# A change to a kernel

A Trainium2 kernel in Tile. Each change is traced through the code before it is run; then its result is given, and at the end why.

## The inputs

From the reference program:

~~~python
D_MODEL = 1024
BATCH = 1
SEQ = 2048
DEPTH = 1
CHUNK = 64
Q_BLOCK = 128
EPS = 1e-6
NEG = -1e30
A_HEADS = 6
A_NOPE = 64
A_ROPE = 32
A_V = 64
A_Q_RANK = 384
A_KV_RANK = 256
A_WIDTH = A_HEADS * A_V
ROPE_THETA = 10000.0
B_HEADS = 5
B_HD = 64
B_WIDTH = B_HEADS * B_HD
B_LEFT_CHUNKS = 8
B_BAND = (B_LEFT_CHUNKS + 1) * CHUNK
REL_CLIP = 128
C_HEADS = 5
C_HD = 64
C_WIDTH = C_HEADS * C_HD
FORGET_BIAS_INIT = 2.0
D_MIX = A_WIDTH + B_WIDTH + C_WIDTH
IN_SIZES = (A_Q_RANK, A_KV_RANK, A_ROPE, A_WIDTH,
            B_WIDTH, B_WIDTH, B_WIDTH, B_WIDTH,
            C_WIDTH, C_WIDTH, C_WIDTH, C_HEADS, C_WIDTH)
N_IN = (A_Q_RANK + A_KV_RANK + A_ROPE + A_WIDTH + 4 * B_WIDTH + 4 * C_WIDTH + C_HEADS)
kernel_name = "hybrid_mla_chunkband_fox_encoder"
_drawn_inputs = setup_inputs
def setup_inputs(seed: int = 0) -> dict:
    key = jax.random.key(seed)
    ks = jax.random.split(key, 16)
    f32 = jnp.float32
    x = jax.random.normal(ks[0], (BATCH, SEQ, D_MODEL), f32)
    c = jax.random.normal(ks[1], (BATCH, D_MODEL), f32)
    start = jax.random.randint(ks[2], (BATCH, 1), 0, 64, dtype=jnp.int32) * CHUNK
    positions = (start + jnp.arange(SEQ, dtype=jnp.int32)[None, :]).astype(jnp.int32)
    w_ada = jax.random.normal(ks[3], (DEPTH, D_MODEL, 3 * D_MODEL), f32) * D_MODEL ** -0.5
    b_ada = jax.random.normal(ks[4], (DEPTH, 3 * D_MODEL), f32) * 0.02
    norm_g = 1.0 + 0.02 * jax.random.normal(ks[5], (DEPTH, D_MODEL), f32)
    w_in = jax.random.normal(ks[6], (DEPTH, D_MODEL, N_IN), f32) * D_MODEL ** -0.5
    a_q_norm_g = 1.0 + 0.02 * jax.random.normal(ks[7], (DEPTH, A_Q_RANK), f32)
    a_w_uq = jax.random.normal(ks[8], (DEPTH, A_Q_RANK, A_HEADS * (A_NOPE + A_ROPE)), f32) * A_Q_RANK ** -0.5
    a_kv_norm_g = 1.0 + 0.02 * jax.random.normal(ks[9], (DEPTH, A_KV_RANK), f32)
    a_w_ukv = jax.random.normal(ks[10], (DEPTH, A_KV_RANK, A_HEADS * (A_NOPE + A_V)), f32) * A_KV_RANK ** -0.5
    b_rel_bias = 0.2 * jax.random.normal(ks[11], (DEPTH, B_HEADS, 2 * REL_CLIP + 1), f32)
    c_forget_b = FORGET_BIAS_INIT + 0.1 * jax.random.normal(ks[12], (DEPTH, C_HEADS), f32)
    w_out = jax.random.normal(ks[13], (DEPTH, D_MIX, D_MODEL), f32) * D_MIX ** -0.5
    final_g = 1.0 + 0.02 * jax.random.normal(ks[14], (D_MODEL,), f32)
    return {"x": x, "c": c, "positions": positions, "w_ada": w_ada, "b_ada": b_ada,
            "norm_g": norm_g, "w_in": w_in, "a_q_norm_g": a_q_norm_g, "a_w_uq": a_w_uq,
            "a_kv_norm_g": a_kv_norm_g, "a_w_ukv": a_w_ukv, "b_rel_bias": b_rel_bias,
            "c_forget_b": c_forget_b, "w_out": w_out, "final_g": final_g}
def setup_inputs(seed=0):
    import zlib
    import numpy as np
    out = dict(_drawn_inputs(seed))
    spreads = {}
    factors = {'b_ada': 3.2,
     'norm_g': 5.762,
     'a_q_norm_g': 8.0,
     'a_kv_norm_g': 8.0,
     'b_rel_bias': 7.492,
     'c_forget_b': 5.321,
     'final_g': 2.899}
    for name, (base, spread) in spreads.items():
        noise = np.random.default_rng([zlib.crc32(name.encode()), seed]).standard_normal(out[name].shape)
        drawn = base * np.exp(spread * noise) if base else spread * noise
        out[name] = __import__('jax').numpy.asarray(drawn.astype(out[name].dtype))
    for name, factor in factors.items():
        out[name] = (out[name] * factor).astype(out[name].dtype)
    return out
~~~

## The kernel

This version passes the check below. Parts that the changes do not touch are left out, as marked.

~~~python
import math
from contextlib import ExitStack
import concourse.bass as bass
import concourse.tile as tile
from concourse import mybir
from concourse._compat import with_exitstack
F32 = mybir.dt.float32
F32R = mybir.dt.float32r
BF16 = mybir.dt.bfloat16
I32 = mybir.dt.int32
AF = mybir.ActivationFunctionType
ALU = mybir.AluOpType
# ... lines 13 to 16 left out
D = 1024
NT = S // 128
HT = 1024
# ... lines 20 to 25 left out
O_BQ, O_BK, O_BV, O_BG = 1056, 1376, 1696, 2016
O_CQQ, O_CK, O_CV, O_CF, O_CG = 2336, 2656, 2976, 3296, 3301
def _groups():
    g = [("L0", list(range(0, 384))), ("L1", list(range(384, 672)))]
    g.append(("VB", list(range(O_BV, O_BV + 320))))
    g.append(("VC", list(range(O_CV, O_CV + 326))))
    for h in range(BH):
        g.append((f"QB{h}", list(range(O_BQ + 64 * h, O_BQ + 64 * h + 64)) + list(range(O_BK + 64 * h, O_BK + 64 * h + 64))))
    for h in range(CH):
        g.append((f"QC{h}", list(range(O_CQQ + 64 * h, O_CQQ + 64 * h + 64)) + list(range(O_CK + 64 * h, O_CK + 64 * h + 64))))
    for i in range(3):
        g.append((f"GA{i}", list(range(O_AG + 128 * i, O_AG + 128 * i + 128))))
    gates = list(range(O_BG, O_BG + 320)) + list(range(O_CG, O_CG + 320))
    for i in range(5):
        g.append((f"G{i}", gates[128 * i:128 * i + 128]))
# ... lines 41 to 49 left out
def kernel_body(ctx: ExitStack, tc: tile.TileContext, a: dict, out: bass.AP):
    nc = tc.nc
    V, A, G, T = nc.vector, nc.scalar, nc.gpsimd, nc.tensor
    dma = nc.sync.dma_start
    const = ctx.enter_context(tc.tile_pool(name="const", bufs=1))
    small = ctx.enter_context(tc.tile_pool(name="small", bufs=4))
    big = ctx.enter_context(tc.tile_pool(name="big", bufs=1))
# ... lines 57 to 59 left out
    def pst(tag, bufs=2):
        return ps.tile([128, 512], F32, tag=tag, name=tag, bufs=bufs)
    def opool(name, bufs=2, side="left"):
# ... lines 63 to 67 left out
    def load_const(name, shape, dt=F32):
        t = const.tile(shape, dt, name="c_" + name)
        dma(out=t, in_=a[name])
# ... lines 71 to 84 left out
    def rotary(pool):
# ... lines 86 to 92 left out
        for e in (9, 21):
            q = math.floor(rest * 2.0 ** e) / 2.0 ** e
            parts.append(q)
            rest -= q
        parts.append(rest)
# ... lines 98 to 104 left out
        V.tensor_tensor(nl, n, nh, op=ALU.subtract)
# ... lines 106 to 114 left out
        V.tensor_tensor(cr, cr, red, op=ALU.add)
        for src, dst in ((red, sin_t), (cr, cos_t)):
            V.tensor_scalar(src, src, PI, -PI, op0=ALU.min, op1=ALU.max)
            A.activation(dst, src, AF.Sin)
    th = const.tile([128, 8], F32, name="th0")
    A.activation(th, c_sb, AF.Tanh, scale=0.5)
    V.scalar_tensor_tensor(th, in0=th, scalar=1.0, in1=c_sb, op0=ALU.add, op1=ALU.mult)
    V.tensor_scalar(cact, th, 0.5, 0.0, op0=ALU.mult, op1=ALU.add)
    def rsqrt(v, n, nm, r=None):
        y = col(nm + "y", n)
        G.tensor_tensor(y, v, mhalf[:, 0:n], op=ALU.pow)
        t = col(nm + "t", n)
        G.tensor_tensor(t, y, y, op=ALU.mult)
        G.tensor_tensor(t, t, v, op=ALU.mult)
        G.tensor_scalar(t, t, -0.5, 1.5, op0=ALU.mult, op1=ALU.add)
        r = col(nm + "r", n) if r is None else r
        G.tensor_tensor(r, y, t, op=ALU.mult)
        return r
    def evac_split(dst_hi, dst_lo, src, scale=None):
        if scale is None:
            A.activation(dst_hi, src, AF.Copy)
            V.tensor_tensor(dst_lo, src, dst_hi.bitcast(F32), op=ALU.subtract)
        else:
            A.activation(dst_hi, src, AF.Copy, scale=scale)
            V.scalar_tensor_tensor(dst_lo, in0=src, scalar=scale, in1=dst_hi.bitcast(F32), op0=ALU.mult, op1=ALU.subtract)
    def load_x(i, xt):
        dma(out=xt, in_=a["x"][128 * i:128 * i + 128, :])
        return xt
    def x_norm(xt, sq, r):
        ss, vv = col("xss"), col("xvv")
        A.activation(sq, xt, AF.Square, accum_out=ss)
        G.tensor_scalar(vv, ss, 1.0 / D, EPS, op0=ALU.mult, op1=ALU.add)
        rsqrt(vv, 1, "xr", r)
    def h_units(hT, x_of, xn_of, tmp_of, ptag, norms=None):
        pairs = []
        for p2 in range(4):
            xns = []
            def norm(j, p2=p2, xns=xns):
# ... lines 153 to 160 left out
                xns.append(xn)
            def turn(k, p2=p2, xns=xns, box={}):
# ... lines 163 to 169 left out
                A.activation(tmp, tp, AF.Identity, scale=sc1[:, k:k + 1], bias=shf[:, k:k + 1])
# ... lines 171 to 173 left out
                (V, G)[k % 2].tensor_tensor(h[:, 1, k, 256 * p2:256 * p2 + 256], tmp, hi.bitcast(F32), op=ALU.subtract)
            pairs.append([lambda j=j, f=norm: f(j) for j in range(2)] + [lambda k=k, f=turn: f(k) for k in range(8)])
# ... lines 176 to 185 left out
    with opool("ada", 2, "right") as pool:
        mod = pst("mx")
        for c in range(2):
            acc = pool.tile([128, D], F32, tag="acc", name="acc")
            if c == 1:
# ... lines 191 to 193 left out
                dma(out=posi, in_=a["positions"])
                dma(out=inv, in_=a["inv_freq"].to_broadcast([128, 16]))
                rotary(pool)
            for k in range(8):
                wa = pool.tile([128, D], F32, tag="wa", name="wa", bufs=8)
                dma(out=wa, in_=a["w_ada"][128 * k:128 * k + 128, D * c:D * c + D])
# ... lines 200 to 209 left out
        V.scalar_tensor_tensor(sc1, in0=sc1, scalar=1.0, in1=ng, op0=ALU.add, op1=ALU.mult)
# ... lines 211 to 217 left out
    V.tensor_scalar(mt, tri, 1.0, BIG, op0=ALU.subtract, op1=ALU.mult)
    sel = const.tile([128, 4, 128], F32R, name="sel")
    raw = wr()
    dma(out=raw[:, 0:512], in_=a["sel"])
    V.tensor_copy(sel.rearrange("p j t -> p (j t)"), raw[:, 0:512])
    mpads = [const.tile([128, 128], F32R, name=f"mpad{i}") for i in range(2)]
    for t in mpads:
        G.memset(t.bitcast(F32), 0.0)
    def late_constants():
        tp = pst("mx")
        T.transpose(tp[:, 0:128], tri, ident)
        V.tensor_scalar(mtt, tp[:, 0:128], 1.0, BIG, op0=ALU.subtract, op1=ALU.mult)
    fbias = const.tile([128, CH], F32, name="fbias")
    dma(out=fbias, in_=a["c_forget_b"].to_broadcast([128, CH]))
    norms = const.tile([128, 8], F32, name="norms")
    latg = const.tile([128, 5], F32, name="latg")
    dma(out=latg[:, 0:3], in_=a["a_q_norm_g"])
    dma(out=latg[:, 3:5], in_=a["a_kv_norm_g"])
# ... lines 236 to 238 left out
    d_k = {(g, h, b): dr.tile([128, 512], F32R, name=f"dk{g}{h}{b}")
           for g, n, bs in (("B", BH, (1,)), ("C", CH, (0, 1))) for h in range(n) for b in bs}
# ... lines 241 to 249 left out
    def small_loads():
        for n in ("ek_a", "eq_a", "ek_b", "eq_b", "ek_c", "eq_c"):
            ext[n] = dr.tile(list(a[n].shape), F32R, name="d_" + n)
            dma(out=ext[n].bitcast(F32), in_=a[n])
        for h in range(BH):
            dma(out=d_e[h], in_=a["rel_e"][h:h + 1, :].to_broadcast([128, 384]))
            dma(out=d_er[h], in_=a["rel_er"][h:h + 1, :].to_broadcast([128, 384]))
    def dcopy(out, in_):
        dma(out=out.bitcast(F32), in_=in_.bitcast(F32))
    carry = const.tile([128, CH], F32, name="carry")
    V.memset(carry, 0.0)
    def gate_row(pool):
        box = {}
        def part(k):
            wa = wr()
            dma(out=wa, in_=a["w_ada"][128 * k:128 * k + 128, 2048:3072])
# ... lines 266 to 275 left out
    def gate_sum(pool, acc):
        bg = pool.tile([1, D], F32, tag="xn", name="bg", bufs=3)
        dma(out=bg, in_=a["b_gate"])
# ... lines 279 to 282 left out
        V.tensor_scalar(bg, bg, 0.5, 0.0, op0=ALU.mult, op1=ALU.add)
        dma(out=d_gate, in_=bg)
    def load_w(pool, grp, nm, bufs, eng):
# ... lines 286 to 288 left out
        for c in range(0, 8 * n, 1024):
            m = min(1024, 8 * n - c)
            raw = wr()
            dma(out=raw[:, 0:m], in_=a["w_in"][:, o + c:o + c + m])
            A.activation(hi[:, c:c + m], raw[:, 0:m], AF.Copy)
            eng.tensor_tensor(lo[:, c:c + m], raw[:, 0:m], hi[:, c:c + m].bitcast(F32), op=ALU.subtract)
        return [t.rearrange("p (k n) -> p k n", k=8) for t in (hi, lo)]
    def mm3_units(dst, terms):
        n = len(terms)
        def one(i):
            lh, ll, rh, rl = terms[i]
            T.matmul(dst, lhsT=lh, rhs=rh, start=i == 0, stop=False)
            T.matmul(dst, lhsT=lh, rhs=rl, start=False, stop=False)
            T.matmul(dst, lhsT=ll, rhs=rh, start=False, stop=i == n - 1)
        return [lambda i=i: one(i) for i in range(n)]
    def mm3(dst, terms):
        for u in mm3_units(dst, terms):
# ... lines 306 to 328 left out
    def store_v(pool, p, heads, first_parity, dst, t):
        vt = pool.tile([128, 6, 128], F32R, tag="vst", name="vst", bufs=2)
        src = p[:, 0:64 * heads].rearrange("p (h d) -> p h d", d=64)
        for par in range(2):
            s0 = (par + first_parity) % 2
            hs = src[:, s0::2, :]
            hi = vt[:, s0:heads:2, 64 * par:64 * par + 64]
            lo = vt[:, s0:heads:2, 64 - 64 * par:128 - 64 * par]
            evac_split(hi, lo, hs)
        dcopy(dst[:, :, t, :].rearrange("h p d -> p h d"), vt[:, 0:heads, :])
    class Spread:
        def __init__(self, units):
            self.units, self.at = units, 0
        def upto(self, share):
            n = len(self.units) if share >= 1 else int(len(self.units) * max(share, 0.0))
            while self.at < n:
                self.units[self.at]()
                self.at += 1
    def stage_lv(half, hT, wt_pool, h_pairs, h_done, first):
        wt = {}
        wt["L0"] = load_w(wt_pool, "L0", "wb", 1, V)
        with opool("lat", 1, "right") as lpool:
# ... lines 351 to 358 left out
            with opool("tmp", 2, "right") as pool:
                rest = latents(half, hT, wt, wt_pool, pool, lath, latl, h_pairs)
            h_done()
            with opool("upw", 1) as pool:
                return values(half, hT, wt, wt_pool, pool, lath, latl, rest, first)
    def latents(half, hT, wt, wt_pool, pool, lath, latl, h_pairs):
# ... lines 365 to 372 left out
        def norm(t, s, n):
            zl, ss = zls[t], ssq[t]
            vv = col("lvv")
            G.tensor_scalar(vv, ss[:, s:s + 1], 1.0 / n, EPS, op0=ALU.mult, op1=ALU.add)
# ... lines 377 to 385 left out
        def lat_kv(t):
# ... lines 387 to 391 left out
            ci, si = cos_t[:, half * 8 + t, :], sin_t[:, half * 8 + t, :]
# ... lines 393 to 398 left out
            V.tensor_tensor(kper[:, 0:16], t1[:, 0, :], t1[:, 1, :], op=ALU.subtract)
# ... lines 400 to 406 left out
        def turn_kpe(b):
# ... lines 408 to 412 left out
            V.tensor_tensor(kp[32:64, :], tp[0:32, :], kp[0:32, :].bitcast(F32), op=ALU.subtract)
            dcopy(d_kpe[half * 2 + b].rearrange("c r t -> (c r) t"), kp)
# ... lines 415 to 420 left out
        def run(steps, other=()):
            o = Spread(list(other))
            for i, u in enumerate(steps):
                u()
                o.upto((i + 1) / len(steps))
# ... lines 426 to 436 left out
        if half == 0:
            late_constants()
        run(turns(1))
    def forget_gate(half, work):
        box = {}
        fl, neg, ab, n, pe, s1, fw = [work[:, 40 * i:40 * i + 40] for i in range(7)]
        sums, fr = work[:, 0:80], work[:, 280:440]
        def chain():
# ... lines 445 to 458 left out
            V.tensor_scalar(ni.bitcast(I32), n, 127.0, -8388608.0, op0=ALU.subtract, op1=ALU.mult)
# ... lines 460 to 470 left out
            V.scalar_tensor_tensor(box["lf"], in0=q, scalar=-2.0, in1=neg, op0=ALU.mult, op1=ALU.subtract)
        def add_up():
# ... lines 473 to 485 left out
            V.tensor_tensor(frv[:, :, :, 1], f8, frf[:, :, :, 0], op=ALU.subtract)
            V.tensor_scalar(frv[:, :, :, 2], frf[:, :, :, 0], -1.0, 0.0, op0=ALU.mult, op1=ALU.add)
            V.tensor_scalar(frv[:, :, :, 3], frf[:, :, :, 1], -1.0, 0.0, op0=ALU.mult, op1=ALU.add)
        def rows(b, pool):
# ... lines 490 to 494 left out
            dcopy(d_f[half * 2 + b], frow)
        return fl, chain, add_up, rows
    def values(half, hT, wt, wt_pool, pool, lath, latl, rest, first):
        wt["VB"] = load_w(wt_pool, "VB", "wb", 1, V)
        fl, chain, add_up, rows = forget_gate(half, pool.tile([128, 440], F32, name="work", bufs=1))
        def val_c(t):
            p = proj_tok(hT, wt["VC"], t, 326)
            V.tensor_tensor(fl[:, 5 * t:5 * t + 5], p[:, 320:325], fbias, op=ALU.add)
            store_v(pool, p, 5, 1, d_vc[half * 2 + t // 4], t % 4)
        def val_b(t):
            p = proj_tok(hT, wt["VB"], t, 320)
            store_v(pool, p, 5, 0, d_vb[half * 2 + t // 4], t % 4)
        def wsplit(src, shape, nm):
# ... lines 508 to 512 left out
            for c in range(0, n, 1024):
                m = min(1024, n - c)
                raw = wr()
                dma(out=raw[:, 0:m], in_=src[:, c:c + m])
                A.activation(hi[:, c:c + m], raw[:, 0:m], AF.Copy)
                G.tensor_tensor(lo[:, c:c + m], raw[:, 0:m], hi[:, c:c + m].bitcast(F32), op=ALU.subtract)
# ... lines 519 to 533 left out
        w_first = load_w(wt_pool, first, "wb", 1, V)
        qst = wt_pool.tile([128, 6, 512], F32R, tag="wahi", name="qst", bufs=1)
        qps = wt_pool.tile([128, 2304], F32, tag="walo", name="qps", bufs=1)
        box = {"st": 0}
# ... lines 538 to 540 left out
        for b in range(2):
            gb = half * 2 + b
            bs = slice(512 * b, 512 * b + 512)
            def positionless(i, w, ks, dst):
# ... lines 545 to 549 left out
                for e in range(2):
                    dcopy(dst[2 * i + e, gb][:, 0:64, :].rearrange("c r t -> r c t"), st[64 * e:64 * e + 64])
            qpt = [qps[:, 192 * t:192 * t + 192] for t in range(4)]
            def rotate(t):
# ... lines 554 to 566 left out
                G.tensor_tensor(qp[:, :, 0, :], tt[:, 0], tt[:, 1], op=ALU.subtract)
                G.tensor_tensor(qp[:, :, 1, :], tt[:, 2], tt[:, 3], op=ALU.add)
# ... lines 569 to 581 left out
            qk = [lambda i=i, w=w, ks=ks, dst=dst: positionless(i, w, ks, dst) for i in range(3)
                  for w, ks, dst in ((w_qn, range(3), d_qa), (w_kn, range(3, 5), d_ka))]
# ... lines 584 to 587 left out
        made = [{}, {}]
        for b in range(2):
            for u in proj_feat_units(hT, lambda: w_first, b, made[b]):
                u()
        return made
    def m_rows(box, pm_of, dst):
# ... lines 594 to 597 left out
        def put():
            tp = pst("mx")
            T.transpose(tp[:, 0:128], box["mp"].bitcast(F32), ident)
            V.tensor_tensor(dst()[96:128, :].rearrange("p (j t) -> p j t", j=4),
# ... lines 602 to 604 left out
    def body_units(pool, kind, tb, par, scale, qk, V_of, sg_of, dst):
        if kind == "B":
            js = [j for j in range(max(0, 4 * tb - 4), 4 * tb + 4)]
            full = 4 * tb - 1 if tb else 0
            js.remove(full)
            js = [full] + js
        else:
            js = list(range(4 * tb + 4))
        box = {}
        o0, o1 = 64 * par, 64 * par + 64
        i0, i1 = 64 - o0, 128 - o0
        def scores(n):
            j = js[n]
            d = j - 4 * tb
            if d >= 0:
                v0, v1 = 128 * d, 512
            elif kind == "B":
                v0, v1 = 0, 128 * (d + 5)
            else:
                v0, v1 = 0, 512
            c0, c1 = v0, v1
            st = pst("st", 3)
            qk(st, j, c0, c1)
            p32 = pool.tile([128, 512], F32, tag="acc" if n == 0 else "p32", name="p32", bufs=2 if n == 0 else 4)
            ph = pool.tile([128, 512], F32R, tag="ph", name="ph", bufs=PB)
            A.activation(ph[:, v0:v1], st[:, v0:v1], AF.Exp, scale=scale)
            A.activation(p32[:, v0:v1], st[:, v0:v1], AF.Exp, scale=scale)
            A.activation(st[:, v0:v1], st[:, v0:v1], AF.Exp, scale=scale)
            box[n] = (st, p32, ph, c0, c1)
        def parts(n):
            st, p32, ph, c0, c1 = box[n]
            pl = pool.tile([128, 512], F32R, tag="pl", name="pl", bufs=PB)
            V.tensor_tensor(pl[:, c0:c1], st[:, c0:c1], ph[:, c0:c1].bitcast(F32), op=ALU.subtract)
            if n == 0:
                box["acc"] = p32
            else:
                acc = box["acc"]
                G.tensor_tensor(acc[:, c0:c1], acc[:, c0:c1], p32[:, c0:c1], op=ALU.add)
            box[n] = (ph, pl, c0, c1)
        def values(n):
            if n == 0:
                box["pv"] = pst("pv", 1)
            pv = box["pv"]
            ph, pl, c0, c1 = box.pop(n)
            vt = V_of(js[n])
            T.matmul(pv[:, c0:c1], lhsT=vt, rhs=ph[:, c0:c1], start=n == 0, stop=False)
            T.matmul(pv[:, c0:c1], lhsT=vt, rhs=pl[:, c0:c1], start=False, stop=n == len(js) - 1)
        def end():
            pv = box["pv"]
            ob = pool.tile([128, 512], F32, tag="oo", name="ob", bufs=2)
            A.activation(ob, pv, AF.Copy)
# ... lines 656 to 662 stand in the diff
            tp = pst("mx")
            s4 = pool.tile([128, 4], F32, tag="s4", name="s4")
            for t in range(4):
                T.transpose(tp[:, 128 * t:128 * t + 128], acc[:, 128 * t:128 * t + 128], ident)
            V.reduce_sum(s4, tp.rearrange("p (j k) -> p j k", j=4), axis=AX.X)
            rs = box["rs"] = pool.tile([128, 4], F32, tag="rs", name="rs")
            V.reciprocal(rs, s4)
        def gate():
# ... lines 671 to 679 stand in the diff
        return pool.tile([128, 512], F32R, tag=tag, name=tag, bufs=bufs)
    def load_v(pool, src, h):
        vt = pool.tile([128, 4, 128], F32R, tag="v", name="v", bufs=KB)
        dcopy(vt, src[h])
        return vt
    class Tiles:
        def __init__(self, pool, names):
            self.pool, self.names, self.w = pool, names, {}
            self.ahead(0)
        def ahead(self, n):
            if n < len(self.names) and self.names[n] not in self.w:
                self.w[self.names[n]] = load_w(self.pool, self.names[n], "w", 2, G if n > 1 else V)
        def get(self, name):
            return self.w[name]
        def used(self, name):
            self.ahead(self.names.index(name) + 1)
    def gate_units(pool, hT, grp, half, pend, key, tiles):
        units = [lambda: tiles.used(grp)]
        for b in (2 * half, 2 * half + 1):
            pb = {}
            units += proj_feat_units(hT, lambda: tiles.get(grp), b - 2 * half, pb)
            def fin(b=b, pb=pb):
                sg = pool.tile([128, 512], F32, tag="sg", name="sg", bufs=4)
                A.activation(sg, pb["p"], AF.Tanh, scale=0.5)
                V.scalar_tensor_tensor(sg, in0=sg, scalar=1.0, in1=pb["p"], op0=ALU.add, op1=ALU.mult)
                pend[key, b] = sg
            units.append(fin)
        return units
    class BCHead:
        def __init__(self, pool, half, hT, hp, pend, tiles):
            self.pool, self.half, self.hT, self.pend, self.tiles = pool, half, hT, pend, tiles
            self.kind, self.h = ("B", hp) if hp < 5 else ("C", hp - 5)
            self.pair, self.par = hp // 2, hp % 2
            self.blocks = [2 * half, 2 * half + 1]
            self.old = [] if half == 0 else ([1] if self.kind == "B" else [0, 1])
            self.kb, self.qb, self.vb = {}, {}, {}
            self.c8 = None
        def ext_k(self, b, k1):
            if self.kind == "B":
                dcopy(k1[64:128, :], ext["ek_b"][:, 512 * b:512 * b + 512])
            else:
                dcopy(k1[64:128, :], ext["ek_c"][:, :])
                dcopy(k1[66:68, :], d_f[b][4 * self.h + 2:4 * self.h + 4, :])
        def load_old(self):
            pool = self.pool
            for b in self.old:
                k1, k2 = slot(pool, "k1", KB), slot(pool, "k2", KB)
                src = d_k[self.kind, self.h, b]
                dcopy(k1[0:64, :], src[64:128, :])
                dcopy(k2, src)
                self.ext_k(b, k1)
                self.kb[b] = (k1, k2)
                self.vb[b] = load_v(pool, (d_vb if self.kind == "B" else d_vc)[b], self.h)
        def bias_load(self):
            pool, h = self.pool, self.h
            te = pool.tile([128, 256], F32, tag="te", name="te", bufs=1)
            dma(out=te, in_=bass.AP(tensor=d_e.tensor, offset=d_e[h].offset + 127, ap=[[383, 128], [1, 256]]))
            tb32 = pool.tile([128, 640], F32, tag="tb32", name="tb32", bufs=2)
            dma(out=tb32[:, 384:640], in_=bass.AP(tensor=d_er.tensor, offset=d_er[h].offset + 127, ap=[[383, 128], [1, 256]]))
            c8 = pool.tile([128, 1], F32, tag="c8", name="c8")
            dma(out=c8, in_=a["rel_er"][h:h + 1, 0:1].to_broadcast([128, 1]))
            self.tb32, self.c8, self.te = tb32, c8, te
        def bias(self):
            pool, te, tb32, c8 = self.pool, self.te, self.tb32, self.c8
            G.tensor_scalar(c8, c8, 8.0, 0.0, op0=ALU.mult, op1=ALU.add)
# ... lines 745 to 750 stand in the diff
            G.tensor_tensor(tel[:, 0:256], te, teh[:, 0:256].bitcast(F32), op=ALU.subtract)
            self.teh, self.tel = teh, tel
        def evac(self, b, p):
            pool = self.pool
            k1, k2 = slot(pool, "k1", KB), slot(pool, "k2", KB)
            q1, q2 = slot(pool, "q1", QB), slot(pool, "q2", QB)
            A.activation(q1[0:64, :], p[0:64, :], AF.Copy)
            A.activation(k1[0:64, :], p[64:128, :], AF.Copy)
            V.tensor_tensor(q2[64:128, :], p[0:64, :], q1[0:64, :].bitcast(F32), op=ALU.subtract)
            V.tensor_tensor(k2[0:64, :], p[64:128, :], k1[0:64, :].bitcast(F32), op=ALU.subtract)
            A.activation(k2[64:128, :], p[64:128, :], AF.Copy)
            A.activation(q2[0:64, :], p[0:64, :], AF.Copy)
            self.kb[b], self.qb[b] = (k1, k2), (q1, q2)
            if (self.kind, self.h, b) in d_k:
                dcopy(d_k[self.kind, self.h, b], k2)
            self.ext_k(b, k1)
            self.vb[b] = load_v(pool, (d_vb if self.kind == "B" else d_vc)[b], self.h)
            if self.kind == "B":
                dcopy(q1[64:96, :], ext["eq_b"][:, 512 * b:512 * b + 512])
            else:
                dcopy(q1[64:96, :], ext["eq_c"][:, :])
                dcopy(q1[64:66, :], d_f[b][4 * self.h:4 * self.h + 2, :])
        def fill(self, mid, made=None):
            grp = f"Q{self.kind}{self.h}"
# ... lines 775 to 790 stand in the diff
            nch = b + 1 if kind == "C" else (2 if b else 1)
            def piece(q, c):
                if "pm" not in box:
                    box["pm"] = pool.tile([128, 4, 4], F32, tag="pm", name="pm")
                pm = box["pm"]
                q1 = self.qb[b][0]
                lhs = q1[0:96, 128 * q:128 * q + 128]
                mx = pst("mx")
                if kind == "C":
                    n = 512 if c < b else 128 * (q + 1)
                    T.matmul(mx[:, 0:n], lhsT=lhs, rhs=kb[c][0][0:96, 0:n], start=True, stop=c < b)
                    if c == b:
                        T.matmul(mx[:, n - 128:n], lhsT=ident_b, rhs=mtt, start=False, stop=True)
                    V.reduce_max(pm[:, q, c:c + 1], mx[:, 0:n], axis=AX.X)
                    return
                if c == nch - 1:
                    kk, s, n = b, 0, 128 * (q + 1)
                    off = 640 - n
                else:
                    kk, s, n, off = b - 1, 128 * q, 128 * (4 - q), 0
                T.matmul(mx[:, 0:n], lhsT=lhs, rhs=kb[kk][0][0:96, s:s + n], start=True, stop=True)
                V.tensor_tensor_reduce(mx[:, 0:n], mx[:, 0:n], self.tb32[:, off:off + n], 1.0, -3e38,
                                       op0=ALU.add, op1=ALU.max, accum_out=pm[:, q, c:c + 1])
            return [lambda q=q, c=c: piece(q, c) for q in range(4) for c in range(nch)] + m_rows(
                box, lambda: box["pm"][:, :, 0:nch], lambda: self.qb[b][0])
        def qk(self, b, st, j, c0, c1):
            k1, k2 = self.kb[j // 4]
            q1, q2 = self.qb[b]
            ks = slice(128 * (j % 4), 128 * (j % 4) + 128)
            d = j - 4 * b
            T.matmul(st[:, c0:c1], lhsT=k2[:, ks], rhs=q2[:, c0:c1], start=True, stop=False)
            if self.kind == "C":
                if d >= 0:
                    T.matmul(st[:, 128 * d:128 * d + 128], lhsT=ident_b, rhs=mt, start=False, stop=False)
            elif d >= -1:
                r0, r1 = max(128 * d, 0), min(128 * d + 256, 512)
                s0 = r0 - 128 * d
                T.matmul(st[:, r0:r1], lhsT=ident_r, rhs=self.teh[:, s0:s0 + r1 - r0], start=False, stop=False)
                T.matmul(st[:, r0:r1], lhsT=ident_r, rhs=self.tel[:, s0:s0 + r1 - r0], start=False, stop=False)
            T.matmul(st[:, c0:c1], lhsT=k1[:, ks], rhs=q1[:, c0:c1], start=False, stop=True)
        def body(self, b):
            return body_units(self.pool, self.kind, b, self.par, 0.125,
                              lambda *x: self.qk(b, *x), lambda j: self.vb[j // 4][:, j % 4, :],
                              lambda: self.pend[self.pair, b], d_o[3 + self.pair, b])
    class AHead:
        kind = "A"
        def __init__(self, pool, half, hT, h, pend):
            self.pool, self.half, self.hT, self.h, self.pend = pool, half, hT, h, pend
            self.pair, self.par = h // 2, h % 2
            self.blocks = [2 * half, 2 * half + 1]
            self.kb, self.qb, self.vb = {}, {}, {}
        def load_kv(self, b):
            pool, h = self.pool, self.h
            k1, k2 = slot(pool, "k1", KB), slot(pool, "k2", KB)
            for c, k in ((0, k1), (1, k2)):
                dcopy(k[0:64, :], d_ka[h, b][c])
                dcopy(k[64:96, :], d_kpe[b][c])
            dcopy(k1[96:128, :], ext["ek_a"][:, 512 * b:512 * b + 512])
            self.kb[b] = (k1, k2)
            self.vb[b] = load_v(pool, d_va[b], h)
        def load_q(self, b):
            q1, q2 = slot(self.pool, "q1", QB), slot(self.pool, "q2", QB)
            for c, q in ((0, q1), (1, q2)):
                dcopy(q[0:96, :], d_qa[self.h, b][c])
            dcopy(q1[96:128, :], ext["eq_a"][:, 512 * b:512 * b + 512])
            self.qb[b] = (q1, q2)
        def fill(self, mid):
            units = [lambda b=b: self.load_kv(b) for b in range(2 * self.half + 1)]
            units.append(lambda: self.load_q(self.blocks[0]))
            units.append(lambda: self.load_kv(self.blocks[1]))
            units.append(lambda: self.load_q(self.blocks[1]))
            return units + mid
        def max_units(self, b):
            pool, box = self.pool, {}
            def piece(q, c):
                if "pm" not in box:
                    box["pm"] = pool.tile([128, 4, 4], F32, tag="pm", name="pm")
                n = 512 if c < b else 128 * (q + 1)
                mx = pst("mx")
                T.matmul(mx[:, 0:n], lhsT=self.qb[b][0][:, 128 * q:128 * q + 128], rhs=self.kb[c][0][:, 0:n], start=True, stop=True)
                V.reduce_max(box["pm"][:, q, c:c + 1], mx[:, 0:n], axis=AX.X)
            return [lambda q=q, c=c: piece(q, c) for q in range(4) for c in range(b + 1)] + m_rows(
                box, lambda: box["pm"][:, :, 0:b + 1], lambda: self.qb[b][1])
        def qk(self, b, st, j, c0, c1):
            k1, k2 = self.kb[j // 4]
            q1, q2 = self.qb[b]
            ks = slice(128 * (j % 4), 128 * (j % 4) + 128)
            T.matmul(st[:, c0:c1], lhsT=k2[0:96, ks], rhs=q1[0:96, c0:c1], start=True, stop=False)
            T.matmul(st[:, c0:c1], lhsT=k1[:, ks], rhs=q1[:, c0:c1], start=False, stop=False)
            T.matmul(st[:, c0:c1], lhsT=k1[:, ks], rhs=q2[:, c0:c1], start=False, stop=True)
        def body(self, b):
            return body_units(self.pool, "A", b, self.par, 96.0 ** -0.5,
                              lambda *x: self.qk(b, *x), lambda j: self.vb[j // 4][:, j % 4, :],
                              lambda: self.pend[("A", self.pair), b], d_o[self.pair, b])
    def load_wo(wo, k):
# ... lines 886 to 892 stand in the diff
            raw = wr()
            o32 = raw.rearrange("p (k t) -> p k t", k=8)
            for k in range(8):
                dma(out=o32[:, k, :], in_=d_o[k, b][:, 128 * t:128 * t + 128])
            oh = pool.tile([128, 1024], F32R, tag="whi", name="oh", bufs=2)
            ol = pool.tile([128, 1024], F32R, tag="wlo", name="ol", bufs=2)
            A.activation(oh, raw, AF.Copy)
            G.tensor_tensor(ol, raw, oh.bitcast(F32), op=ALU.subtract)
            xt = wr()
            dma(out=xt, in_=a["x"][128 * i:128 * i + 128, :])
            box.update(oh=oh.rearrange("p (k t) -> p k t", k=8), ol=ol.rearrange("p (k t) -> p k t", k=8), xt=xt)
        def run(c, k):
            if k == 0:
                box["p"] = pst("pj")
                sl = slice(512 * c, 512 * c + 512)
                box["u"] = mm3_units(box["p"], [(box["oh"][:, n, :], box["ol"][:, n, :], wo[:, 0, n, sl], wo[:, 1, n, sl]) for n in range(8)])
            box["u"][k]()
            if k == 7:
                sl = slice(512 * c, 512 * c + 512)
                y = pool.tile([128, 512], F32, tag="oo", name="y", bufs=2)
                V.tensor_tensor(y, box["p"], gate[c], op=ALU.mult)
                G.tensor_tensor(box["xt"][:, sl], y, box["xt"][:, sl], op=ALU.add)
        def end():
            xt = box["xt"]
            ss, vv = col("xss"), col("xvv")
# ... lines 918 to 934 stand in the diff
        def settle():
            if part:
                part.pop()()
            if len(behind) == LAG or behind and not todo[0]:
                values, end, t = behind.pop(0)
                values()
                if end:
                    end()
                    tail.extend((clock[0] + d, u) for d, u in zip((1, 3), t))
        def step(scores, share, maxima):
            settle()
            if scores:
                scores[0]()
                part.append(scores[1])
                behind.append(scores[2:])
                todo[0] -= 1
            while tail and tail[0][0] <= clock[0]:
                tail.pop(0)[1]()
            for spread, upto in zip((fill,) + maxima, share):
                spread.upto(upto)
            clock[0] += 1
        def tiles_of(body):
            units, end, t = body
            return [(*u[:2], u[2], end if n == len(units) - 1 else None, t) for n, u in enumerate(units)]
        todo = [10 ** 6]
        for n, head in enumerate(heads):
            nxt = heads[n + 1] if n + 1 < len(heads) else None
            fill = Spread(nxt.fill(mids.get(n, [])) if nxt else mids.get(n, []))
            b0, b1 = head.blocks
            m1 = Spread(head.max_units(b1))
            m2 = Spread(nxt.max_units(nxt.blocks[0])) if nxt else Spread([])
            u0, u1 = tiles_of(head.body(b0)), tiles_of(head.body(b1))
            n0, n1 = len(u0), len(u1)
            if not nxt:
# ... lines 969 to 975 stand in the diff
    hT = hT0
    for half in range(2):
        if half == 0:
            made = stage_lv(0, hT, wt_pool, [h0[0][2:]] + h0[1:], lambda: h0p.__exit__(None, None, None), "QB0")
            small_loads()
            wtp.__exit__(None, None, None)
        else:
            with opool("wt", 1) as wt_pool:
                made = stage_lv(1, hT, wt_pool, [], lambda: None, "QB0")
        KB = 4 + 2 * half
        with opool("xx") as pool:
            pend = {}
            for tag, n, bufs in (("sg", 512, 4), ("p32", 512, 4), ("k1", 512, KB), ("v", 512, KB), ("oo", 512, 2), ("q1", 512, QB),
                                 ("oa", 512, 2), ("ph", 512, PB), ("pl", 512, PB), ("k2", 512, KB), ("q2", 512, QB),
                                 ("whi", 1024, 2), ("wlo", 1024, 2)):
                pool.tile([128, n], F32 if tag in ("sg", "p32", "oo", "oa") else F32R, tag=tag, name=tag, bufs=bufs)
            if half == 0:
                order = ["B0", "B1", "A0", "A1", "B2", "B3", "A2", "A3", "B4", "C0", "C1", "C2", "C3", "C4", "A4", "A5"]
# ... lines 994 to 1000 stand in the diff
                    names.append("Q" + order[n + 1])
                if n in mid:
                    names.append(mid[n])
            tiles = Tiles(pool, names)
            def gates(grp):
                key = ("A", int(grp[2])) if grp[1] == "A" else int(grp[1])
                return gate_units(pool, hT, grp, half, pend, key, tiles)
            heads = [AHead(pool, half, hT, int(o[1]), pend) if o[0] == "A" else
                     BCHead(pool, half, hT, int(o[1]) + (5 if o[0] == "C" else 0), pend, tiles) for o in order]
            mids = {n: gates(g) for n, g in mid.items()}
            if half == 0:
                mids[3] = mids.get(3, []) + gate_row(pool)
                mids[7] = mids.get(7, []) + [lambda t=t: x_norm(load_x(8 + t, wr()), pool.tile([128, D], F32, tag="xn", name="sq", bufs=3),
                                              norms[:, t:t + 1]) for t in range(8)]
                nxt = []
                def next_h():
                    if not nxt:
                        nxt.append(big.tile([128, 2, 8, HT], F32R, tag="big", name="hT"))
                    return nxt[0]
                h1 = h_units(next_h, lambda t: load_x(8 + t, wr()), lambda: pool.tile([128, D], F32, tag="xn", name="xn", bufs=3),
                             lambda k: pool.tile([128, 256], F32, tag=("teh", "tel")[k % 2], name="htmp", bufs=2), "pj", norms)
                h1 = sum(h1, [])
                mids[13], mids[14], mids[15] = h1[:16], h1[16:32], h1[32:]
            else:
                box, fg, gate = {}, [], []
                def get_rows():
                    for src, dst in ((a["final_g"], fg), (d_gate, gate)):
                        for c, tag in enumerate(("teh", "tel")):
                            t = pool.tile([128, 512], F32, tag=tag, name="row", bufs=2)
                            dma(out=t, in_=src[:, 512 * c:512 * c + 512].to_broadcast([128, 512]))
# ... lines 1031 to 1046 stand in the diff
    import numpy as np
    c = {}
    c["ident"] = np.eye(128, dtype=np.float32)
    k = np.arange(128)
    c["tri"] = (k[:, None] <= k[None, :]).astype(np.float32)
    m = np.zeros((128, 512), np.float32)
    for t in range(4):
        for base in (0, 64, 96):
            m[base + t, 128 * t:128 * t + 128] = 1.0
    c["sel"] = m
    c["inv_freq"] = (10000.0 ** (-np.arange(0, 32, 2) / 32)).astype(np.float32)[None, :]
    t = np.arange(S)
    tl, odd = t // 128, (t // 64) % 2
    ek = np.zeros((32, S), np.float32)
    eq = np.zeros((32, S), np.float32)
    ek[0:8] = 1.0
    for i in range(16):
        ek[8 + i] = np.where((tl == i) & (odd == 1), -BIG, 0.0)
        eq[8 + i] = np.where((tl == i) & (odd == 0), 1.0, 0.0)
    c["ek_a"], c["eq_a"] = ek, eq
    ek = np.zeros((64, S), np.float32)
    eq = np.zeros((32, S), np.float32)
    for i in range(16):
        ek[i] = np.where((tl == i) & (odd == 1), -BIG, 0.0)
        eq[i] = np.where((tl == i) & (odd == 0), 1.0, 0.0)
        ek[16 + i] = np.where((tl == i - 4) & (odd == 0), -BIG, 0.0)
        eq[16 + i] = np.where((tl == i) & (odd == 1), 1.0, 0.0)
    ek[32:40] = 1.0
    c["ek_b"], c["eq_b"] = ek, eq
    ek = np.zeros((64, 512), np.float32)
    eq = np.zeros((32, 512), np.float32)
    ek[0:2] = 1.0
    ek[32:40] = 1.0
    eq[2:4] = 1.0
    c["ek_c"], c["eq_c"] = ek, eq
    return c
def _layout(i):
    import numpy as np
    def kp(w):
        return w.reshape(-1, 128, w.shape[-1]).transpose(1, 0, 2)
    r = {}
    r["x"] = i["x"][0]
    r["c"] = i["c"][0].reshape(8, 128).T
    r["positions"] = i["positions"][0].reshape(NT, 128).T
    r["w_ada"] = i["w_ada"][0]
    r["b_ada"] = i["b_ada"][0].reshape(24, 128).T
    r["b_gate"] = i["b_ada"][:, 2048:]
    r["norm_g"] = i["norm_g"][0].reshape(8, 128).T
    r["a_q_norm_g"] = i["a_q_norm_g"][0].reshape(3, 128).T
    r["a_kv_norm_g"] = i["a_kv_norm_g"][0].reshape(2, 128).T
# ... lines 1097 to 1111 left out
def kernel(**inputs):
# ... lines 1113 to 1119 left out
    aps = {n: nc.dram_tensor("in_" + n, v.shape, mybir.dt.from_np(v.dtype), kind="ExternalInput").ap()
           for n, v in arrays.items()}
    o = nc.dram_tensor("out_0", (S, D), F32, kind="ExternalOutput").ap()
# ... lines 1123 to 1126 left out
~~~

## The check

Each version is built for the chip and then run in the instruction-level simulator with its race detector on. The run must end, and the outputs must be finite and agree with the reference within bounds. A version can fail by a data race, a semaphore race, a deadlock, NaN or inf, wrong values, a read of memory that it has not written, or a refusal by the build. The simulator fills memory that was never written with NaN and refuses most reads of bytes that still belong to an earlier tile. Tile gives a tile its slot at its first write; tiles of one tag take their slots in the order in which the code first writes them, while other ready work may be reordered; a deadlock over slots is found when the kernel is built. The race detector takes semaphore waits and drains, with what follows from them, as order. Queue order serves between TensorE's matmuls and transposes, except in the row-tile case below; on another engine it does not order a compute instruction's write after an earlier compute instruction's read, whatever the distance. It also counts as data races, when nothing orders them, two engines on one PSUM bank and 32-partition quadrant, reads included; two matmuls from different row tiles of one tiling mode into one bank and quadrant; and two Pool instructions in which different Q7 cores both read or both write the same 16 partitions, the cores being counted from each operand's start partition. A wait on an engine's compute instruction covers its earlier compute instructions. Most reads of SBUF or PSUM bytes last written under another tensor's name are refused, padding included.

## Change 1, to the kernel above

~~~diff
--- before.py
+++ after.py
@@ -656,7 +656,6 @@
             oa = pool.tile([128, 512], F32, tag="oa", name="oa", bufs=2)
             A.activation(oa[o0:o1, :], ob[i0:i1, :], AF.Copy)
             G.tensor_tensor(oa[o0:o1, :], oa[o0:o1, :], ob[o0:o1, :], op=ALU.add)
-            G.tensor_tensor(oa[o0:o1, :], oa[o0:o1, :], sg_of()[o0:o1, :], op=ALU.mult)
             box["oa"] = oa
         def sums():
             acc = box["acc"]
@@ -671,9 +670,10 @@
             rb = pst("mx")
             for t in range(4):
                 T.transpose(rb[:, 128 * t:128 * t + 128], box["rs"][:, t:t + 1].to_broadcast([128, 128]), ident)
-            oo = pool.tile([128, 512], F32, tag="oo", name="oo", bufs=2)
-            V.tensor_tensor(oo[o0:o1, :], rb[o0:o1, :], box["oa"][o0:o1, :], op=ALU.mult)
-            dma(out=dst[o0:o1, :], in_=oo[o0:o1, :])
+            gr, oa = pool.tile([128, 512], F32, tag="oo", name="gr", bufs=2), box["oa"]
+            V.tensor_tensor(gr[o0:o1, :], rb[o0:o1, :], sg_of()[o0:o1, :], op=ALU.mult)
+            G.tensor_tensor(oa[o0:o1, :], oa[o0:o1, :], gr[o0:o1, :], op=ALU.mult)
+            dma(out=dst[o0:o1, :], in_=oa[o0:o1, :])
         return [(lambda n=n: scores(n), lambda n=n: parts(n), lambda n=n: values(n)) for n in range(len(js))], end, [sums, gate]
     QB, PB, LAG = 3, 3, 3
     def slot(pool, tag, bufs):
@@ -745,6 +745,8 @@
             G.memset(tb32[:, 0:384], 0.0)
             G.tensor_scalar(tb32[:, 384:640], tb32[:, 384:640], 8.0, c8, op0=ALU.mult, op1=ALU.subtract)
             G.tensor_scalar(te, te, 8.0, c8, op0=ALU.mult, op1=ALU.subtract)
+        def bias_split(self):
+            pool, te = self.pool, self.te
             teh = pool.tile([128, 512], F32R, tag="teh", name="teh", bufs=2)
             tel = pool.tile([128, 512], F32R, tag="tel", name="tel", bufs=2)
             A.activation(teh[:, 0:256], te, AF.Copy)
@@ -775,16 +777,20 @@
             units = [] if made else [lambda: self.tiles.used(grp)]
             if self.kind == "B":
                 units.append(self.bias_load)
+                if made:
+                    units.append(self.bias)
             for n, b in enumerate(self.blocks):
                 pb = made[n] if made else {}
                 if not made:
                     units += proj_feat_units(self.hT, lambda: self.tiles.get(grp), b - 2 * self.half, pb)
-                if n == 0 and self.kind == "B":
+                if n == 0 and self.kind == "B" and not made:
                     units.append(self.bias)
                 units.append(lambda b=b, pb=pb: self.evac(b, pb["p"]))
                 if n == 0:
                     units.append(self.load_old)
                     units += mid
+            if self.kind == "B":
+                units.insert(len(units) if made else -3, self.bias_split)
             return units
         def max_units(self, b):
             kb, kind, pool, box = self.kb, self.kind, self.pool, {}
@@ -886,7 +892,7 @@
         raw = wr()
         dma(out=raw, in_=a["w_out"][128 * k:128 * k + 128, :])
         A.activation(wo[:, 0, k, :], raw, AF.Copy)
-        (V, G)[k % 2].tensor_tensor(wo[:, 1, k, :], raw, wo[:, 0, k, :].bitcast(F32), op=ALU.subtract)
+        G.tensor_tensor(wo[:, 1, k, :], raw, wo[:, 0, k, :].bitcast(F32), op=ALU.subtract)
     def out_units(pool, wo, gate, fg, i):
         b, t, box = i // 4, i % 4, {}
         def begin():
@@ -918,17 +924,17 @@
             A.activation(box["oh"].rearrange("p k t -> p (k t)"), xt, AF.Square, accum_out=ss)
             G.tensor_scalar(vv, ss, 1.0 / D, EPS, op0=ALU.mult, op1=ALU.add)
             r = rsqrt(vv, 1, "xr")
-            if i < 8:
+            if i < 12:
                 A.activation(xt, xt, AF.Copy, scale=r)
             for c in range(2):
                 sl = slice(512 * c, 512 * c + 512)
-                if i < 8:
+                if i < 12:
                     G.tensor_tensor(xt[:, sl], xt[:, sl], fg[c], op=ALU.mult)
                 else:
                     V.scalar_tensor_tensor(xt[:, sl], in0=xt[:, sl], scalar=r, in1=fg[c], op0=ALU.mult, op1=ALU.mult)
             dma(out=out[128 * i:128 * i + 128, :], in_=xt)
         return [begin] + [lambda c=c, k=k: run(c, k) for c in range(2) for k in range(8)] + [end]
-    def attention(heads, made, first, mids):
+    def attention(heads, made, first, mids, last):
         Spread(heads[0].fill([], made) + first).upto(1)
         Spread(heads[0].max_units(heads[0].blocks[0])).upto(1)
         tail, clock, behind, part = [], [0], [], []
@@ -969,7 +975,10 @@
                 todo[0] = n0 + n1
             for i, u in enumerate(u0):
                 step(u, (((i + 1) / (n0 + n1)) ** 0.8, (i + 1) / (n0 - 1)), (m1,))
+            late = Spread([] if nxt else last)
             for i, u in enumerate(u1):
+                if not nxt:
+                    late.upto((i - 3) / (n1 - 4))
                 step(u, (((n0 + i + 1) / (n0 + n1)) ** 0.8, (i + 1 - 0.4 * n1) / (0.6 * n1 - 1) if i + 1 < n1 else 1), (m2,))
         while behind or tail:
             step(None, (), ())
@@ -994,7 +1003,7 @@
                 mid = {1: "GA0", 2: "G1", 5: "GA1", 6: "G2", 9: "G3", 11: "G4", 12: "GA2"}
             else:
                 order = ["B0", "B1", "B2", "B3", "B4", "C0", "C1", "C2", "C3", "C4", "A0", "A1", "A2", "A3", "A4", "A5"]
-                mid = {1: "G1", 3: "G2", 5: "G3", 7: "G4", 9: "GA0", 10: "GA1", 13: "GA2"}
+                mid = {1: "G1", 3: "G2", 5: "G3", 7: "G4", 9: "GA0", 10: "GA1", 12: "GA2"}
             names = ["G0"]
             for n in range(16):
                 if n < 15 and order[n + 1][0] != "A":
@@ -1031,16 +1040,17 @@
                             dst.append(t)
                 def get_wo():
                     box["wo"] = big.tile([128, 2, 8, D], F32R, tag="big", name="wo")
-                mids[12] = mids.get(12, []) + [get_rows, get_wo] + [lambda k=k: load_wo(box["wo"], k) for k in range(8)]
+                mids[12] = mids.get(12, []) + [get_rows, get_wo] + [lambda k=k: load_wo(box["wo"], k) for k in range(4)]
+                mids[13] = [lambda k=k: load_wo(box["wo"], k) for k in range(4, 8)]
                 def outs(i):
                     return [lambda: box.update({i: out_units(pool, box["wo"], gate, fg, i)})] + [lambda j=j: box[i][j]() for j in range(18)]
-                for n, r in ((14, range(4)), (15, range(4, 8))):
+                for n, r in ((13, range(2)), (14, range(2, 6)), (15, range(6, 8))):
                     mids[n] = mids.get(n, []) + [u for i in r for u in outs(i)]
-            attention(heads, made, gates("G0"), mids)
+            attention(heads, made, gates("G0"), mids, [u for i in range(8, 12) for u in outs(i)] if half else [])
             if half == 0:
                 hT = nxt[0]
             else:
-                for i in range(8, 16):
+                for i in range(12, 16):
                     for u in outs(i):
                         u()
 def _constants():
~~~

### Trace

1. The hunks in order.
 - `end()`: the `oa` by `sg` multiply on Pool goes away. Tags `oa`, `sg`.
 - `gate()`: a new tile `gr` on tag `oo` (2 slots) takes `rb` times `sg`. Pool multiplies it into `oa`, and the DMA to `dst` now reads `oa`.
 - `bias` is split: `bias_split` makes `teh`/`tel`, and `fill` places the new unit.
 - `load_wo`: the low part is always computed on Pool.
 - `out_units.end`: the bound 8 becomes 12.
 - `attention`: a new argument `last`, spread through the last head's `u1` by `late.upto((i - 3) / (n1 - 4))`.
 - `mid` of half 1: `GA2` moves from 13 to 12.
 - `mids`: weights 4 to 7 move to head 13, and `outs` are divided over heads 13, 14 and 15.
 - The call passes rows 8 to 11 as `last`; the tail loop starts at 12.

2. Operands of `end` and `gate`. `V.tensor_tensor(gr[o0:o1, :], rb[o0:o1, :], sg_of()[o0:o1, :], op=ALU.mult)` has one PSUM input, which the Trainium skill's PSUM page allows VectorE; two would not work. The Pool multiply touches only SBUF tiles `oa` and `gr`, all starting at `o0`. `oa[o0:o1]` is written by the ACT copy and the Pool add before it is read, and `gr[o0:o1]` is written one line earlier. The DMA reads the same 64 rows. The numbers are the same product in another order.

3. Does the later read of `sg` collide with its four slots? Each group takes two slots, so a group reuses those of the group two before it. The delay from a block's last scores to its gate is needed. With `LAG = 3`, `behind` holds 3 entries after a step. In the following steps i=0, 1, 2 the three are popped, so `end` runs at i=2. The tail entries are `clock + 1` and `clock + 3`, so `sums` runs at i=3 and `gate` at i=5.
 In half 1, `GA2` fills during head 12 and reuses the slots of `GA0`, read by heads 10 and 11. The last such read is head 11's block 3 gate at i=5 of head 12. The second `fin` comes after six load units and most of the gate units. With 28 steps it falls well past i=5, unless the unprinted `proj_feat_units` is very short. In half 0, `GA2` at head 12 reuses `G3` (C1, C2), with 12 steps; with about 8 units per projection its second `fin` lands near i=8, again after i=5. `G1` at head 2 has its second `fin` as the last unit. No slot cycle shows.

4. Slots of `oa` and `oo`. `oa` lives from `end` to `gate`, three steps, and two ends are at least four scores apart, so 2 slots serve. `ob`, `gr` and `y` are each consumed by the next Pool or ACT lines. That closes.

5. `bias_split`. For `made` the order is `bias_load`, `bias`, `evac`, `load_old`, `evac`, then the split at the end. Otherwise the split is inserted three from the end, after `bias`, which sits before the first `evac`. The readers of `teh` and `tel` are in `qk`, called by that head's body after its fill has run to share 1. `max_units` reads `tb32` only, which `bias` still writes. `te` has one slot, and the next `bias_load` belongs to the next head's fill, after this split. All is written before it is read.

6. `wo` and the constants rows. `mids[12]` starts with the `GA2` units, which read `hT`, and `get_wo` comes after them, so `wo` takes the one `big` slot at its first write, after the projections of `hT` have finished. Since 13 is no longer a key of `mid`, `mids[13] = [...]` overwrites nothing. It loads weights 4 to 7 before `outs(0)` and `outs(1)` in the same list. Rows 0 to 7 have `b = i // 4` equal to 0 or 1, blocks finished in half 0. `GA2` is needed by heads 14 and 15, and is made in head 12.

7. The new `last`. It holds `outs(8)` to `outs(11)`, 4 × 19 = 76 units, with `b = i // 4 = 2`. Unit 0 builds the list, and unit 1 is `begin`, which issues `dma(out=o32[:, k, :], in_=d_o[k, b][:, 128 * t:128 * t + 128])` for all k from 0 to 7. Are all eight `d_o[k, 2]` written by then?
 The last head is A5 in half 1: `blocks` are 2 and 3, `pair` = 2, `par` = 1. Its block 2 writes `d_o[2, 2]` rows 64 to 127, through the DMA in `gate`. A4 wrote rows 0 to 63. Block 2 belongs to no other half, so A5 alone writes these rows.

8. The step at which that gate is issued. `u0` has n0 = 4·2+4 = 12 steps and `u1` has n1 = 16. After the last step of `u0`, `behind` holds entries 9, 10 and 11. In `u1`, i=0 pops 9, i=1 pops 10, and i=2 pops 11 and runs `end`. With clock C at i=2, `sums` is due at C+1 and `gate` at C+3. One step raises the clock by one, so the gate is issued inside step i=5. `todo[0]` is 28 at the head's start and 16 here, so the quicker draining does not apply.

9. The step at which `begin` is issued. `late.upto` stands before `step` in the loop. For i=0 to 3 the share is at most 0, so no unit runs. At i=4 it is 1/12, and `int(76 / 12)` = 6 units run: the list, `begin`, and four matmul units of row tile 8. At i=5 it is 2/12, 12 units, still before that step's gate. At the last trip, i=15, it is 12/12 and all 76 have run.
 So `begin` for row 8 is traced at i=4, and the DMA that writes `d_o[2, 2]` rows 64 to 127 is traced at i=5.

10. Can Tile put this right? Its dependencies come from the order in which the code issues accesses. The read comes first, so the later store is ordered after it as a write after a read. No wait holds the read back for a store that has not been traced. Rows 64 to 127 of columns 0 to 127 of `d_o[2, 2]` are therefore read with nothing ever written there. They go into `raw`, `oh` and `ol`, and row tile 8 of the output would carry NaN on. The other tiles of block 2 start at units 19, 38 and 57, at i=7 or later, past the gate, and are fine.

11. Weighing. The Pool, `sg`, `bias` and `wo` moves close on the printed lines, save for the projection unit count noted in step 3. The early `begin` is certain on every schedule, as the order of issue is fixed in Python. The order between the read and the later store is kept, so no race is expected. The first failure forecast is the read of never-written bytes of `d_o[2, 2]`, with NaN as its consequence.

Verdict before the run: it reads memory that it has not written, or goes out of bounds (chance of passing: 4 in 100).

### Result

The version produced NaN or inf.

~~~text
NonfiniteError: do22_354 has 8192 nan elements, 50%
~~~

## Trying a fix

Step 9 found this fault: `begin` of row tile 8, traced at i=4, precedes the gate at i=5. `do22_354` is likely `d_o[2, 2]`; its 8192 NaN elements are the unwritten 64 rows by 128 columns, 50% of that read. The repair starts `late` at i=6.

~~~diff
--- before.py
+++ after.py
@@ -979,5 +979,5 @@
             for i, u in enumerate(u1):
                 if not nxt:
-                    late.upto((i - 3) / (n1 - 4))
+                    late.upto((i - 5) / (n1 - 6))
                 step(u, (((n0 + i + 1) / (n0 + n1)) ** 0.8, (i + 1 - 0.4 * n1) / (0.6 * n1 - 1) if i + 1 < n1 else 1), (m2,))
         while behind or tail:
~~~

At i=5 the share is 0; at i=6 it is 1/10 and 7 units run, after the gate's store was traced. At i=15 all 76 have run. Row tiles 8 to 11 still follow one another beside row tile 7, so at most two rows hold `whi`, `wlo` and `pj` slots, as in the version that built. The denser spread leaves a small scheduling risk, and later faults could have been hidden, but little new code remains unrun. Chance of passing: 91 in 100.

The patched version passed the check.

The pass confirms that `begin` of row tile 8 now follows the store in `gate`. It proves neither the slot argument for every spread nor behaviour on a chip, where the patched version was not run. The patch cures the fault. It gives up two trips of overlap: 76 units share ten trips instead of twelve. Calling `late.upto((i - 4) / (n1 - 5))` after `step` would also put the read behind the store.

## Why change 1 failed

Tile draws the dependencies between accesses to the same bytes from the order in which the code issues them, so a read issued before its writer gets no wait for it.

A chip would be harmed as well: the DMA would load whatever that DRAM held, so the output would be wrong (not run). The kernel before the change issued rows 8 to 15 after `attention` returned, with every tail unit drained.

The trace in hindsight. Steps 8 and 9 decided it, and their counts stand. The verdict's label missed: the run reported the read of never-written bytes as NaN, the value that the check fills them with, and not as a read of unwritten memory.

Step 3 rested partly on the unprinted `proj_feat_units`. Change 1 was built and ran, which settles its doubt over `sg` slots; the pass of the patched version settles for the simulator the `oa`, `bias_split` and `wo` moves, which that version keeps. The onward spread of NaN into `raw`, `oh` and `ol` in step 10 was not shown, since the message reports the tensor read.

To carry over. When work that reads a tile is moved into the loop that also produces it, count the step at which the delayed store is issued, through its lag and tail delays, and compare it with the first trip whose share reaches the read.
